# A change to a kernel

A Trainium2 kernel in Tile. Each change is traced through the code before it is run; then its result is given, and at the end why.

## The inputs

From the reference program:

~~~python
D_MODEL = 1024
BATCH = 1
SEQ = 512
DEPTH = 2
N_MIXERS = 2
N_A = (DEPTH + 1) // 2
N_B = DEPTH // 2
M_HEADS = 8
M_QK_DIM = 64
M_V_DIM = D_MODEL // M_HEADS
M_CHUNK = 64
M_F_BIAS_LO = 3.0
M_F_BIAS_HI = 6.0
M_IN_WIDTH = 2 * M_HEADS * M_QK_DIM + 2 * D_MODEL + 4 * M_HEADS
DILATED_GROUPS = ((128, 1), (512, 4), (2048, 16))
N_GROUPS = len(DILATED_GROUPS)
A_HEADS = 8
A_HEAD_DIM = D_MODEL // A_HEADS
A_IN_WIDTH = N_GROUPS * 3 * A_HEADS * A_HEAD_DIM
ROPE_DIM = A_HEAD_DIM // 4
ROPE_THETA = 500000.0
NEG_INF = -1e30
FFN_HIDDEN = -(-(8 * D_MODEL) // (3 * 256)) * 256
PLE_DIM = 256
EPS = 1e-6
kernel_name = "hybrid_mlstm_dilated_attn_encoder"
_first_inputs = setup_inputs
_narrow_inputs = setup_inputs
~~~

The reference program's inputs, by name, type and shape:

~~~text
x: float32 [1, 512, 1024]
p: float32 [2, 1, 512, 256]
positions: int32 [1, 512]
norm_mix: float32 [2, 1024]
a_w_in: float32 [1, 1024, 3104]
a_gate_bias: float32 [1, 32]
a_head_norm: float32 [1, 8, 128]
a_w_out: float32 [1, 1024, 1024]
b_w_in: float32 [1, 1024, 9216]
b_w_out: float32 [1, 1024, 1024]
norm_ffn: float32 [2, 1024]
w_gate: float32 [2, 1024, 2816]
w_up: float32 [2, 1024, 2816]
w_down: float32 [2, 2816, 1024]
norm_ple: float32 [2, 1024]
ple_gate: float32 [2, 1024, 1024]
ple_proj: float32 [2, 256, 1024]
final_norm: float32 [1024]
~~~

## The kernel

This version passes the check below.

~~~python
import math
from contextlib import ExitStack
import numpy as np
import concourse.bass as bass
import concourse.tile as tile
from concourse import mybir
from concourse._compat import with_exitstack
from concourse.masks import make_identity
F32 = mybir.dt.float32
F32R = mybir.dt.float32r
I32 = mybir.dt.int32
AF = mybir.ActivationFunctionType
ALU = mybir.AluOpType
AX = mybir.AxisListType
PSUM = bass.MemoryType.PSUM
DRAM = bass.MemoryType.DRAM
S, D, P = 512, 1024, 128
KT = D // P
NH = 8
FF = 2816
JT = FF // P
EPS = 1e-6
NEG = -1e30
WST = 3
@with_exitstack
def encoder_kernel(
    ctx: ExitStack,
    tc: tile.TileContext,
    x: bass.AP,
    p: bass.AP,
    positions: bass.AP,
    norm_mix: bass.AP,
    a_w_in: bass.AP,
    a_gate_bias: bass.AP,
    a_head_norm: bass.AP,
    a_w_out: bass.AP,
    b_w_in: bass.AP,
    b_w_out: bass.AP,
    norm_ffn: bass.AP,
    w_gate: bass.AP,
    w_up: bass.AP,
    w_down: bass.AP,
    norm_ple: bass.AP,
    ple_gate: bass.AP,
    ple_proj: bass.AP,
    final_norm: bass.AP,
    out: bass.AP,
    stop: str = "",
    dbg=None,
):
    nc = tc.nc
    V, A, G, T = nc.vector, nc.scalar, nc.gpsimd, nc.tensor
    cst = ctx.enter_context(tc.tile_pool(name="cst", bufs=1))
    up = ctx.enter_context(tc.tile_pool(name="up", bufs=1))
    wp = ctx.enter_context(tc.tile_pool(name="wp", bufs=1))
    sm = ctx.enter_context(tc.tile_pool(name="sm", bufs=1))
    pp = ctx.enter_context(tc.tile_pool(name="pp", bufs=1, space=PSUM))
    dr = ctx.enter_context(tc.tile_pool(name="dr", bufs=1, space=DRAM))
    cnt = [0]
    def nm(s):
        cnt[0] += 1
        return f"{s}_{cnt[0]}"
    def ut(shape=(P, S), dt=F32, tag="u", bufs=62):
        return up.tile(list(shape), dt, tag=tag, name=nm(tag), bufs=bufs)
    def small(shape, tag, bufs=2, dt=F32):
        return sm.tile(list(shape), dt, tag=tag, name=nm(tag), bufs=bufs)
    def ps(tag="pj", shape=(P, S), bufs=3):
        return pp.tile(list(shape), F32, tag=tag, name=nm(tag), bufs=bufs)
    def f(t):
        return t.bitcast(F32)
    def a_tile(t, i):
        return t[:, i * P:(i + 1) * P]
    def b_tile(t, r):
        return t[:, r::4]
    def tok_b(t):
        return t.rearrange("p (u r) -> p r u", r=4)
    def b_ord(t):
        return t.rearrange("p (r u) -> p r u", r=4)
    def wload(src, r0, nk, c0, ncol=256):
        stg = wp.tile([P, KT, 256], F32, tag="wst", name=nm("wst"), bufs=WST)
        nc.sync.dma_start(
            stg[:, :nk, :ncol],
            src[r0:r0 + nk * P, c0:c0 + ncol].rearrange("(k p) c -> p k c", p=P))
        return stg
    def wsplit(src, shape, eng=V):
        hi = wp.tile(list(shape), F32R, tag="wh", name=nm("wh"), bufs=3)
        lo = wp.tile(list(shape), F32R, tag="wl", name=nm("wl"), bufs=3)
        A.copy(hi, src)
        eng.tensor_tensor(lo, src, f(hi), op=ALU.subtract)
        return hi, lo
    def wcols(stg, nk, c, eng=V):
        return wsplit(stg[:, :nk, c * P:(c + 1) * P], (P, nk, P), eng)
    def mm3(o, ah, al, bh, bl, start, stop_):
        T.matmul(o, ah, bh, start=start, stop=False)
        T.matmul(o, ah, bl, start=False, stop=False)
        T.matmul(o, al, bh, start=False, stop=stop_)
    ident = cst.tile([P, P], F32, name="ident")
    make_identity(nc, ident)
    ones = cst.tile([P, 1], F32, name="ones")
    V.memset(ones, 1.0)
    warm = small((P, 1), "warm", 1)
    A.copy(warm, ones)
    hT = [cst.tile([P, S], F32, name=f"hT{k}") for k in range(KT)]
    NW_MIX, NW_FFN, NW_PLE, NW_HEAD = 0, 16, 32, 48
    nrow, nrow2 = ut((16, P)), ut((40, P))
    nw = cst.tile([P, 56], F32, name="nw")
    def norm_cols(rows, c0):
        t = ps("s", (P, rows.shape[0]), 3)
        T.transpose(t, rows, ident[:rows.shape[0], :rows.shape[0]])
        V.tensor_copy(nw[:, c0:c0 + rows.shape[0]], t)
    xt = [[None] * 2 for _ in range(4)]
    for hf in range(2):
        for i in range(4):
            if 4 * hf + i == 2:
                nc.sync.dma_start(nrow, norm_mix.rearrange("l (k p) -> (l k) p", p=P))
            t = ut()
            nc.sync.dma_start(t, x[0, i * P:(i + 1) * P, hf * 512:(hf + 1) * 512])
            xt[i][hf] = t
    for idx, src in enumerate((norm_ffn, norm_ple)):
        nc.sync.dma_start(nrow2[16 * idx:16 * idx + 16, :], src.rearrange("l (k p) -> (l k) p", p=P))
    nc.sync.dma_start(nrow2[32:40, :], a_head_norm.rearrange("l k p -> (l k) p"))
    norm_cols(nrow, 0)
    class Norm:
        def __init__(self, wcol):
            self.wcol = wcol
            self.xh, self.xl = [], []
            self.q = None
            self.rcol = None
        def add(self, k, square=True):
            h = hT[k]
            w = nw[:, self.wcol + k:self.wcol + k + 1]
            hi, lo = ut(dt=F32R), ut(dt=F32R)
            A.activation(hi, h, AF.Copy, scale=w)
            V.scalar_tensor_tensor(lo, h, w, f(hi), op0=ALU.mult, op1=ALU.subtract)
            self.xh.append(hi)
            self.xl.append(lo)
            if square:
                self.square(k)
        def square(self, k):
            s = ut()
            A.activation(s, hT[k], AF.Square)
            if self.q is None:
                self.q = s
            else:
                (G if k < KT - 1 else V).tensor_tensor(self.q, self.q, s, op=ALU.add)
        def stats(self, btiles=False):
            sp = ps("s", (P, 8), 3)
            for i in range(4):
                T.matmul(sp[:, i:i + 1], a_tile(self.q, i), ones, start=True, stop=True)
                if btiles:
                    T.matmul(sp[:, 4 + i:5 + i], b_tile(self.q, i), ones, start=True, stop=True)
            self.rcol = rsqrt_cols(sp[:, :8 if btiles else 4], 8 if btiles else 4, 1.0 / D)
        def bcast(self, by_pe=False):
            if by_pe:
                bp = ps("s", (P, S), 3)
                for i in range(4):
                    T.matmul(bp[:, i * P:(i + 1) * P], self.rcol[:, i:i + 1].to_broadcast([P, P]), ident,
                             start=True, stop=True)
                self.rB = ut()
                V.tensor_copy(self.rB, bp)
                return
            d = dr.tile([S], F32, tag="rbd", name=nm("rbd"), bufs=2)
            nc.sync.dma_start(d.rearrange("(i p) -> p i", p=P), self.rcol[:, 0:4])
            self.rB = ut()
            nc.sync.dma_start(self.rB, d.partition_broadcast(P))
        def ra(self, i):
            return self.rcol[:, i:i + 1]
        def rb(self, r):
            return self.rcol[:, 4 + r:5 + r]
    nhalf = cst.tile([P, 8], F32, name="nhalf")
    G.memset(nhalf, -0.5)
    def rsqrt_cols(src, n, scale):
        ms = small((P, n), f"ms{n}")
        V.tensor_scalar(ms, src, scale, EPS, op0=ALU.mult, op1=ALU.add)
        r = small((P, n), f"rs{n}")
        t = small((P, n), f"rt{n}")
        G.tensor_tensor(r, ms, nhalf[:, :n], op=ALU.pow)
        G.tensor_tensor(t, r, r, op=ALU.mult)
        G.tensor_tensor(t, t, ms, op=ALU.mult)
        G.tensor_scalar(t, t, -0.5, 1.5, op0=ALU.mult, op1=ALU.add)
        G.tensor_tensor(r, r, t, op=ALU.mult)
        return r
    ssx = small((P, 2, 4), "ssx", 1)
    for hf in range(2):
        for i in range(4):
            t = ut()
            A.activation(t, xt[i][hf], AF.Square, accum_out=ssx[:, hf, i:i + 1])
    def done(tiles):
        for k, t in enumerate(tiles):
            nc.sync.dma_start(dbg[k * P:(k + 1) * P, :], t)
    NROW = 40
    keep = ut((NROW, S))
    G.memset(keep, 1.0)
    G.memset(keep[0:8].rearrange("p (i t) -> p i t", i=4)[:, :, 0:1], 0.0)
    G.memset(keep[32:40].rearrange("p (i t) -> p i t", i=4)[:, :, 127:128], 0.0)
    m = ut((NROW, S))
    c = ut((NROW, S))
    G.memset(m, 0.0)
    G.memset(c, 0.0)
    gs = cst.tile([NROW, 3, 4], F32, name="gs")
    G.memset(gs, 0.0)
    bm = ut()
    G.memset(bm, 0.0)
    n = Norm(NW_MIX)
    for k in range(KT):
        tp = ps("s", (P, S), 3)
        for r in range(4):
            T.transpose(tp[:, r * P:(r + 1) * P],
                        xt[r][k // 4][:, (k % 4) * P:(k % 4 + 1) * P], ident)
        V.tensor_copy(hT[k], tp)
        n.add(k, False)
        if k == 3:
            V.tensor_tensor(ssx[:, 0], ssx[:, 0], ssx[:, 1], op=ALU.add)
            n.rcol = rsqrt_cols(ssx[:, 0], 4, 1.0 / D)
    a_in = a_w_in[0]
    gsm = small((P, KT, 4, 8), "gsm", 1)
    nc.scalar.dma_start(gsm.rearrange("p k b c -> p k (b c)"),
                        a_in[:, 3072:3104].rearrange("(k p) c -> p k c", p=P))
    gst = wp.tile([P, KT, 256], F32, tag="wst", name="gst", bufs=WST)
    G.memset(gst[:, :, :P], 0.0)
    G.tensor_copy(gst[:, :, :P].rearrange("p k (b c) -> p k b c", b=4)[:, :, :, 0:8], gsm)
    gbias = cst.tile([NROW, 2], F32, name="gbias")
    G.memset(gbias, 0.0)
    for e in range(4):
        g0 = 32 * (e % 2)
        nc.scalar.dma_start(gbias[g0:g0 + 8, e // 2:e // 2 + 1],
                            a_gate_bias[:, 8 * e:8 * e + 8].rearrange("a e -> e a"))
    gh, gl = wcols(gst, KT, 0)
    gp = ps()
    for k in range(KT):
        mm3(gp, gh[:, k], gl[:, k], n.xh[k], n.xl[k], k == 0, k == KT - 1)
    n.bcast(by_pe=True)
    ig = ut((NROW, S))
    zf = ut((NROW, S))
    V.tensor_tensor(ig, gp[0:NROW], n.rB[0:NROW], op=ALU.mult)
    V.tensor_tensor(zf, gp[64:64 + NROW], n.rB[64:64 + NROW], op=ALU.mult)
    V.tensor_scalar(ig, ig, gbias[:, 0:1], None, op0=ALU.add)
    lf = ut((NROW, S))
    A.activation(lf, zf, AF.Abs, bias=gbias[:, 1:2])
    A.activation(lf, lf, AF.Exp, scale=-1.0)
    A.activation(lf, lf, AF.Ln, bias=1.0)
    V.tensor_scalar(zf, zf, gbias[:, 1:2], 0.0, op0=ALU.add, op1=ALU.min)
    V.tensor_tensor(lf, zf, lf, op=ALU.subtract)
    V.tensor_tensor_scan(c[0:8], keep[0:8], lf[0:8], 0.0, ALU.mult, ALU.add)
    V.tensor_tensor_scan(c[32:40, ::-1], keep[32:40, ::-1], lf[32:40, ::-1], 0.0, ALU.mult, ALU.add)
    V.tensor_tensor_scan(m[0:8], lf[0:8], ig[0:8], 0.0, ALU.add, ALU.max)
    V.tensor_tensor_scan(m[32:40, ::-1], lf[32:40, ::-1], ig[32:40, ::-1], 0.0, ALU.add, ALU.max)
    arow = ut((NROW, S))
    V.tensor_tensor(arow, c, m, op=ALU.subtract)
    ad = dr.tile([16, S], F32, name="ad")
    nc.sync.dma_start(ad[0:8], arow[0:8])
    nc.sync.dma_start(ad[8:16], arow[32:40])
    V.tensor_tensor(bm[0:NROW], ig, c, op=ALU.subtract)
    A.activation(bm[64:64 + NROW], m, AF.Exp, scale=-1.0)
    c4 = c.rearrange("p (i t) -> p i t", i=4)
    V.tensor_copy(gs[0:8, 0, :], c4[0:8, :, 127])
    V.tensor_copy(gs[32:40, 0, :], c4[32:40, :, 0])
    V.tensor_tensor(gs[0:8, 1, 0:3], gs[0:8, 0, 0:3], gs[0:8, 0, 1:4], op=ALU.add)
    V.tensor_tensor(gs[0:8, 2, 0:2], gs[0:8, 1, 0:2], gs[0:8, 0, 2:4], op=ALU.add)
    V.tensor_tensor(gs[32:40, 1, 1:4], gs[32:40, 0, 1:4], gs[32:40, 0, 0:3], op=ALU.add)
    V.tensor_tensor(gs[32:40, 2, 2:4], gs[32:40, 1, 2:4], gs[32:40, 0, 0:2], op=ALU.add)
    gx = ut((NROW, 12, NROW))
    V.tensor_tensor(gx, ident[:NROW, :NROW].unsqueeze(1).to_broadcast([NROW, 12, NROW]),
                    gs.rearrange("p d i -> p (d i)").unsqueeze(2).to_broadcast([NROW, 12, NROW]), op=ALU.mult)
    bcol = cst.tile([P, 5, 4, NROW], F32, name="bcol")
    amask = cst.tile([P, 2, P], F32, name="amask")
    G.memset(amask, 0.0)
    for d, sg in ((0, 1), (1, -1)):
        G.affine_select(out=amask[:, d, :], in_=amask[:, d, :], pattern=[[sg, P]], compare_op=ALU.is_ge,
                        fill=NEG, base=0, channel_multiplier=-sg)
    def rowload(src, c0, eng=V):
        stg = wload(src, 0, KT, c0)
        return [wsplit(stg[:, 4 * e:4 * e + 4, :], (P, 4, 256), eng) for e in range(2)]
    def rowproj(src, c0, xsl, evict, halves=None):
        halves = halves or rowload(src, c0)
        for i in range(4):
            o = ps("pj", (P, 256), 3)
            for k in range(KT):
                wh, wl = halves[k // 4]
                mm3(o, xsl(n.xh[k], i), xsl(n.xl[k], i), wh[:, k % 4], wl[:, k % 4], k == 0, k == KT - 1)
            evict(o, i)
    def pair_proj(pr):
        stg = wp.tile([P, KT, 256], F32, tag="wst", name=nm("wst"), bufs=WST)
        for e in range(2):
            nc.sync.dma_start(stg[:, :, e * P:(e + 1) * P],
                              a_in[:, 512 * e + P * pr:512 * e + P * pr + P].rearrange("(k p) c -> p k c", p=P))
        qk = []
        for e in range(2):
            wh, wl = wcols(stg, KT, e, V if pr else G)
            o = ps()
            for k in range(KT):
                mm3(o, wh[:, k], wl[:, k], n.xh[k], n.xl[k], k == 0, k == KT - 1)
            t = ut()
            V.tensor_tensor(t, o, n.rB, op=ALU.mult)
            for hh in range(2):
                own, oth = (slice(64 * g, 64 * g + 64) for g in (hh, 1 - hh))
                if e == 0:
                    hi, lo = ut(dt=F32R), ut(dt=F32R)
                    A.activation(hi[own], t[own], AF.Copy, scale=0.125)
                    A.activation(hi[oth], t[own], AF.Copy, scale=0.125)
                    V.scalar_tensor_tensor(lo[own], t[own], 0.125, f(hi[own]), op0=ALU.mult, op1=ALU.subtract)
                    V.scalar_tensor_tensor(lo[oth], t[own], 0.125, f(hi[own]), op0=ALU.mult, op1=ALU.subtract)
                    qk.append((hi, lo))
                else:
                    st = ut(dt=F32R)
                    A.copy(st[own], t[own])
                    V.tensor_tensor(st[oth], t[own], f(st[own]), op=ALU.subtract)
                    qk.append(st)
        vt = [ut((P, 2, P + 1)) for _ in range(4)]
        for i in range(4):
            G.memset(vt[i][:, :, P:P + 1], 1.0)
        rowproj(a_in, D + 256 * pr, a_tile, lambda o, i: A.activation(
            vt[i][:, :, 0:P], o.rearrange("p (h d) -> p h d", h=2), AF.Copy, scale=n.ra(i)),
            rowload(a_in, D + 256 * pr, V if pr else G))
        return qk, vt
    def gate_proj(pr):
        og = [ut((P, 2, 256)) for _ in range(2)]
        def o_evict(o, i):
            t = og[i // 2][:, i % 2]
            A.activation(t, o, AF.Sigmoid, scale=n.ra(i))
        rowproj(a_in, 2 * D + 256 * pr, a_tile, o_evict)
        return og
    late = {}
    def bcast_rows(h):
        rows = []
        for d in range(2):
            ab = ut()
            nc.sync.dma_start(ab, ad[8 * d + h].partition_broadcast(P))
            rows.append(ab.rearrange("p (i q) -> p i q", i=4))
        return rows
    mh, ml = [], []
    def mlstm_pair(pr, qk, vt):
        hs = [ut() for _ in range(2)]
        ssq = small((P, 2, 4), "ssq", 4)
        def weigh(hh):
            h = 2 * pr + hh
            rows = bcast_rows(h)
            (qh, ql), k = qk[hh], qk[2 + hh]
            pt = [[None] * 4, [None] * 4]
            for s in range(4):
                sp = ps("s", (P, S), 3)
                T.matmul(sp, k[:, s * P:(s + 1) * P], qh, start=True, stop=False)
                T.matmul(sp, k[:, s * P:(s + 1) * P], ql, start=False, stop=True)
                for d in range(2):
                    w = ut()
                    w4 = w.rearrange("p (i q) -> p i q", i=4)
                    e = 32 * d + h
                    late["pool"] = G.tensor_tensor(w4[:, s], rows[d][:, s], amask[:, d, :], op=ALU.add)
                    n_ = 3 - s if d == 0 else s
                    if n_:
                        js = slice(s + 1, 4) if d == 0 else slice(0, s)
                        g = bcol[:, 1:1 + n_, s, e] if d == 0 else bcol[:, n_:0:-1, s, e]
                        G.tensor_tensor(w4[:, js], rows[d][:, js], g.unsqueeze(2).to_broadcast([P, n_, P]), op=ALU.add)
                    lo, hi = (s * P, S) if d == 0 else (0, (s + 1) * P)
                    A.activation(w[:, lo:hi], w[:, lo:hi], AF.Exp, bias=bcol[:, 0, s, e:e + 1])
                    V.tensor_tensor(w[:, lo:hi], w[:, lo:hi], sp[:, lo:hi], op=ALU.mult)
                    pt[d][s] = w
            return pt
        def values_of(hh, pt):
            h = 2 * pr + hh
            for j in range(4):
                o = ps("o", (P, 2, P + 1), 2)
                for d in range(2):
                    ks = list(range(0, j + 1)) if d == 0 else list(range(j, 4))
                    for s in ks:
                        T.matmul(o[:, d, :], pt[d][s][:, j * P:(j + 1) * P], vt[s][:, hh, :],
                                 start=s == ks[0], stop=s == ks[-1])
                den = small((P, 2), "den", 4)
                V.scalar_tensor_tensor(den, o[:, :, P], -1.0, bcol[:, 4, j, h::32], op0=ALU.mult, op1=ALU.max)
                V.tensor_tensor(den, o[:, :, P], den, op=ALU.max)
                V.reciprocal(den, den)
                dst = hs[hh][:, j * P:(j + 1) * P]
                A.activation(dst, o[:, 0, 0:P], AF.Copy, scale=den[:, 0:1])
                V.scalar_tensor_tensor(dst, o[:, 1, 0:P], den[:, 1:2], dst, op0=ALU.mult, op1=ALU.add)
                sq = small((P, P), "sq", 2)
                A.activation(sq, dst, AF.Square, accum_out=ssq[:, hh, j:j + 1])
        pts = [weigh(0), weigh(1)]
        for hh in range(2):
            values_of(hh, pts[hh])
        return hs, ssq
    def finish_pair(pr, hs, ssq, og):
        rn = rsqrt_cols(ssq.rearrange("p h i -> p (h i)"), 8, 1.0 / P)
        for hh in range(2):
            h = 2 * pr + hh
            tp = ps("s", (P, S), 3)
            for j in range(4):
                dst = hs[hh][:, j * P:(j + 1) * P]
                V.scalar_tensor_tensor(dst, dst, rn[:, 4 * hh + j:4 * hh + j + 1],
                                       og[j // 2][:, j % 2, hh * P:hh * P + P], op0=ALU.mult, op1=ALU.mult)
                T.transpose(a_tile(tp, j), dst, ident)
            w = nw[:, NW_HEAD + h:NW_HEAD + h + 1]
            hi, lo = ut(dt=F32R), ut(dt=F32R)
            A.activation(hi, tp, AF.Copy, scale=w)
            V.scalar_tensor_tensor(lo, tp, w, f(hi), op0=ALU.mult, op1=ALU.subtract)
            mh.append(hi)
            ml.append(lo)
    first = pair_proj(0)
    norm_cols(nrow2, 16)
    bp = ps("s", (P, 4, P), 3)
    for i in range(4):
        T.transpose(bp[:, i, :], bm[:, i * P:(i + 1) * P], ident)
    A.copy(bcol[:, 0], bp[:, :, 0:NROW])
    A.copy(bcol[:, 4], bp[:, :, 64:64 + NROW])
    gb = ps("s", (P, 3, 4 * NROW), 3)
    T.matmul(gb.rearrange("p d e -> p (d e)"), ones[:NROW].to_broadcast([NROW, P]),
             gx.rearrange("p a b -> p (a b)"), start=True, stop=True)
    V.tensor_copy(bcol[:, 1:4].rearrange("p d i e -> p (d i e)"), gb.rearrange("p d e -> p (d e)"))
    cells = [mlstm_pair(pr, *(pair_proj(pr) if pr else first)) for pr in range(4)]
    ogs = [gate_proj(0)]
    for pr in range(4):
        if pr < 3:
            ogs.append(gate_proj(pr + 1))
        finish_pair(pr, *cells[pr], ogs[pr])
    def colproj(src, xh, xl, nk, evict, ncols):
        for c2 in range(ncols // 256):
            o = [ps(), ps()]
            for k0 in range(0, nk, KT):
                kn = min(KT, nk - k0)
                st = wload(src, k0 * P, kn, 256 * c2)
                for cc in range(2):
                    wh, wl = wcols(st, kn, cc)
                    for k in range(kn):
                        mm3(o[cc], wh[:, k], wl[:, k], xh[k0 + k], xl[k0 + k],
                            k0 + k == 0, k0 + k == nk - 1)
                    if k0 + kn == nk:
                        evict(o[cc], 2 * c2 + cc)
    def residual(nxt):
        def ev(o, k):
            V.tensor_tensor(hT[k], o, hT[k], op=ALU.add)
            nxt.add(k)
        return ev
    nf = Norm(NW_FFN)
    colproj(a_w_out[0], mh, ml, KT, residual(nf), D)
    if stop == "mix0":
        return done(hT)
    nf.stats()
    nf.bcast()
    def ffn(l, n, nxt, rows=True):
        ah, al = [], []
        for j2 in range(JT // 2):
            sg = wload(w_gate[l], 0, KT, 256 * j2)
            su = wload(w_up[l], 0, KT, 256 * j2)
            for cc in range(2):
                og_ = ps()
                wh, wl = wcols(sg, KT, cc)
                for k in range(KT):
                    mm3(og_, wh[:, k], wl[:, k], n.xh[k], n.xl[k], k == 0, k == KT - 1)
                gt = ut()
                V.tensor_tensor(gt, og_, n.rB, op=ALU.mult)
                A.activation(gt, gt, AF.Silu)
                ou = ps("o", (P, S), 2)
                wh, wl = wcols(su, KT, cc)
                for k in range(KT):
                    mm3(ou, wh[:, k], wl[:, k], n.xh[k], n.xl[k], k == 0, k == KT - 1)
                u = ut()
                V.tensor_tensor(u, ou, n.rB, op=ALU.mult)
                V.tensor_tensor(u, u, gt, op=ALU.mult)
                hi, lo = ut(dt=F32R), ut(dt=F32R)
                A.copy(hi, u)
                V.tensor_tensor(lo, u, f(hi), op=ALU.subtract)
                ah.append(hi)
                al.append(lo)
        pt = ple_in(l)
        colproj(w_down[l], ah, al, JT, residual(nxt), D)
        if rows:
            nxt.stats()
            nxt.bcast()
        return pt
    def ple_in(l):
        rows = []
        for r in range(4):
            t = ut((P, 256))
            nc.sync.dma_start(t, p[l, 0, r * P:(r + 1) * P, :])
            rows.append(t)
        ph, pl = [], []
        for k in range(2):
            tp = ps("s", (P, S), 3)
            for r in range(4):
                T.transpose(tp[:, r * P:(r + 1) * P], rows[r][:, k * P:(k + 1) * P], ident)
            hi, lo = ut(dt=F32R), ut(dt=F32R)
            A.copy(hi, tp)
            V.tensor_tensor(lo, tp, f(hi), op=ALU.subtract)
            ph.append(hi)
            pl.append(lo)
        return ph, pl
    def ple(l, n, nxt, pt):
        ph, pl = pt
        pend = {}
        def ev(o, k):
            t = ut()
            V.tensor_tensor(t, o, n.rB, op=ALU.mult)
            A.activation(t, t, AF.Sigmoid)
            c2, cc = k // 2, k % 2
            if cc == 0:
                pend["w"] = wload(ple_proj[l], 0, 2, 256 * c2)
            wh, wl = wcols(pend["w"], 2, cc)
            o2 = ps("s", (P, S), 3)
            for kk in range(2):
                mm3(o2, wh[:, kk], wl[:, kk], ph[kk], pl[kk], kk == 0, kk == 1)
            V.tensor_tensor(t, t, o2, op=ALU.mult)
            V.tensor_tensor(hT[k], t, hT[k], op=ALU.add)
            nxt.add(k)
        colproj(ple_gate[l], n.xh, n.xl, KT, ev, D)
        nxt.stats(btiles=True)
        nxt.bcast()
    with tc.issue_after(late["pool"].ins):
        ROPE = 32
        inv = (500000.0 ** (-np.arange(0, ROPE, 2, dtype=np.float64) / ROPE)).astype(np.float32)
        frow = small((1, 32), "frow", 1)
        for e in range(16):
            G.memset(frow[:, e::16], float(inv[e]))
        fps = ps("s", (32, 1), 3)
        T.matmul(fps, frow, ones[0:1, :], start=True, stop=True)
        fcol = small((32, 1), "fcol", 1)
        V.tensor_copy(fcol, fps)
        pi = ut((32, S), I32)
        nc.gpsimd.dma_start(pi, positions[0].partition_broadcast(32))
        ang = ut((32, S))
        V.tensor_copy(ang, pi)
        V.tensor_scalar(ang, ang, fcol, None, op0=ALU.mult)
        MAGIC = 1.5 * 2.0 ** 23
        C1 = 6.28125
        C2 = float(np.float32(np.round((2 * math.pi - C1) * 2 ** 21) / 2 ** 21))
        C3 = float(np.float32(2 * math.pi - C1 - C2))
        sgn = cst.tile([32, 1], F32, name="sgn")
        G.memset(sgn, 1.0)
        G.memset(sgn[0:16], -1.0)
        def trig(t, shift):
            kq = ut((32, S))
            V.tensor_scalar(kq, ang, 1.0 / (2 * math.pi), shift / (2 * math.pi), op0=ALU.mult, op1=ALU.add)
            V.tensor_scalar(kq, kq, MAGIC, None, op0=ALU.add)
            V.tensor_scalar(kq, kq, -MAGIC, None, op0=ALU.add)
            V.scalar_tensor_tensor(t, kq, -C1, ang, op0=ALU.mult, op1=ALU.add)
            V.scalar_tensor_tensor(t, kq, -C2, t, op0=ALU.mult, op1=ALU.add)
            V.scalar_tensor_tensor(t, kq, -C3, t, op0=ALU.mult, op1=ALU.add)
            if shift:
                V.tensor_scalar(t, t, shift, None, op0=ALU.add)
            lim = 3.1415925
            V.tensor_scalar(t, t, lim, -lim, op0=ALU.min, op1=ALU.max)
            A.activation(t, t, AF.Sin)
        RS = cst.tile([32, S], F32, name="RS")
        RC = cst.tile([P, S], F32, name="RC")
        trig(RS, 0.0)
        trig(RC[0:32], math.pi / 2)
        gA = cst.tile([P, 3, 2, P], F32, name="gA")
        G.memset(gA, 0.0)
        for e in range(3):
            blk = gA[:, e, 0]
            G.affine_select(out=blk, in_=blk, pattern=[[1, P]], compare_op=ALU.is_ge,
                            fill=NEG, base=64, channel_multiplier=-1)
            G.affine_select(out=blk, in_=blk, pattern=[[-1, P]], compare_op=ALU.is_ge,
                            fill=NEG, base=64, channel_multiplier=1)
            lf_, rt_ = gA[:, e, 1, 64:P], gA[:, e, 1, 0:64]
            if e == 0:
                G.memset(lf_, NEG)
            else:
                G.affine_select(out=lf_, in_=lf_, pattern=[[1, 64]], compare_op=ALU.is_ge,
                                fill=NEG, base=0, channel_multiplier=-1)
            if e == 2:
                G.memset(rt_, NEG)
            else:
                G.affine_select(out=rt_, in_=rt_, pattern=[[-1, 64]], compare_op=ALU.is_ge,
                                fill=NEG, base=64 - P, channel_multiplier=1)
        gB = cst.tile([P, 2, P], F32, name="gB")
        G.tensor_copy(gB[:, 0], gA[:, 0, 0])
        cls = small((4, P), "cls", 1)
        G.memset(cls, 1.0)
        G.affine_select(out=cls, in_=cls, pattern=[[0, 32], [1, 4]], compare_op=ALU.is_equal,
                        fill=0.0, base=0, channel_multiplier=-1)
        cps = ps("s", (P, P), 3)
        T.matmul(cps, cls, cls, start=True, stop=True)
        V.tensor_scalar(gB[:, 1], cps, -NEG, NEG, op0=ALU.mult, op1=ALU.add)
    def swap(src, nq, to_b):
        d = dr.tile([S, nq], F32, tag=f"swd{nq}", name=nm("swd"), bufs=3)
        va = d.rearrange("(i p) q -> p i q", p=P)
        vb = d.rearrange("(u r) q -> u r q", r=4)
        o = small((P, 4, nq), f"swo{nq}", 3)
        nc.sync.dma_start(va if to_b else vb, src)
        nc.sync.dma_start(o, vb if to_b else va)
        return o
    npl = Norm(NW_PLE)
    pt = ffn(0, nf, npl)
    if stop == "ffn0":
        return done(hT)
    n1 = Norm(NW_MIX + 8)
    ple(0, npl, n1, pt)
    if stop == "ple0":
        return done(hT)
    n = n1
    rB = n.rB
    V.scalar_tensor_tensor(RS, RS, sgn, rB[0:32], op0=ALU.mult, op1=ALU.mult)
    V.tensor_tensor(RC[0:32], RC[0:32], rB[0:32], op=ALU.mult)
    A.copy(RC[32:64], rB[32:64])
    A.copy(RC[64:P], rB[64:P])
    b_in = b_w_in[0]
    SC = P ** -0.5
    def col(g, s, h):
        return ((g * 3 + s) * NH + h) * P
    def rope_evict(o, dst, b_layout):
        view = tok_b if b_layout else (lambda t: t)
        V.tensor_tensor(dst, view(o), view(RC), op=ALU.mult)
        sh = ut((32, S))
        V.stream_shuffle(sh, o[0:32], [(e + 16) % 32 for e in range(32)])
        G.tensor_tensor(sh, sh, RS, op=ALU.mult)
        G.tensor_tensor(dst[0:32], dst[0:32], view(sh), op=ALU.add)
    def values(pr):
        vs = []
        for g in range(3):
            t = [ut((P, 2, 256)) for _ in range(2)]
            scl = n.ra if g == 0 else n.rb
            rowproj(b_in, col(g, 2, 2 * pr), a_tile if g == 0 else b_tile, lambda o, i: A.activation(
                t[i // 2][:, i % 2], o, AF.Copy, scale=scl(i)))
            vs.append([t[i // 2][:, i % 2] for i in range(4)])
        t = [ut((P, 2, 256)) for _ in range(2)]
        side = [t[i // 2][:, i % 2] for i in range(4)]
        for i in range(4):
            if i < 3:
                G.tensor_copy(side[i][0:64], vs[0][i + 1][0:64])
            else:
                G.memset(side[i][0:64], 0.0)
            if i > 0:
                G.tensor_copy(side[i][64:P], vs[0][i - 1][64:P])
            else:
                G.memset(side[i][64:P], 0.0)
        vs.append(side)
        return vs
    def qk_head(h):
        res = {}
        for g in range(3):
            for s in range(2):
                c0 = col(g, s, h)
                stg = wp.tile([P, KT, 256], F32, tag="wst", name=nm("wst"), bufs=WST)
                nc.sync.dma_start(stg[:, :, :P], b_in[:, c0:c0 + P].rearrange("(k p) c -> p k c", p=P))
                wh, wl = wcols(stg, KT, 0)
                o = ps("o", (P, S), 2) if h == 0 and g + s == 1 else ps()
                for k in range(KT):
                    mm3(o, wh[:, k], wl[:, k], n.xh[k], n.xl[k], k == 0, k == KT - 1)
                if g == 0 and s == 1:
                    t = ut()
                    rope_evict(o, t, False)
                    t4 = t.rearrange("p (i t) -> p i t", i=4)
                    kh, kl = ([ut((P, 2, 256), F32R) for _ in range(2)] for _ in range(2))
                    for b, i0, ni, c0, w, i1, c1 in ((0, 0, 2, 0, P, 0, 0), (1, 0, 2, 0, P, 2, 0),
                                                     (0, 0, 2, P, 64, 1, 0), (1, 0, 1, P, 64, 3, 0),
                                                     (0, 1, 1, 192, 64, 0, 64), (1, 0, 2, 192, 64, 1, 64)):
                        d = (slice(None), slice(i0, i0 + ni), slice(c0, c0 + w))
                        z = t4[:, i1:i1 + ni, c1:c1 + w]
                        A.copy(kh[b][d], z)
                        G.tensor_tensor(kl[b][d], z, f(kh[b][d]), op=ALU.subtract)
                    for kk in (kh, kl):
                        G.memset(f(kk[1])[:, 1, P:192], 0.0)
                        G.memset(f(kk[0])[:, 0, 192:256], 0.0)
                    t = (kh, kl)
                elif g == 0:
                    t = ut()
                    rope_evict(o, t, False)
                    hi, lo = ut(dt=F32R), ut(dt=F32R)
                    A.copy(hi, t)
                    V.tensor_tensor(lo, t, f(hi), op=ALU.subtract)
                    t = (hi, lo)
                else:
                    t = ut()
                    rope_evict(o, b_ord(t), True)
                res[g, s] = t
        return res
    def scores(qk):
        pA = [ut((P, 2, 256)) for _ in range(2)]
        pB = [ut((P, 2, 256)) for _ in range(2)]
        mx = small((P, 2, 4), "mx", 2)
        st = small((P, 4, 2), "st", 2)
        dB = small((P, 4), "dB", 2)
        ng = small((P, 2, 4), "ng", 2)
        (qh, ql), (kh, kl) = qk[0, 0], qk[0, 1]
        for i in range(4):
            o = ps("s", (P, 256), 3)
            mm3(o, a_tile(qh, i), a_tile(ql, i), kh[i // 2][:, i % 2], kl[i // 2][:, i % 2], True, True)
            e = 0 if i == 0 else (2 if i == 3 else 1)
            V.tensor_tensor_reduce(pA[i // 2][:, i % 2], o, gA[:, e].rearrange("p s t -> p (s t)"),
                                   1.0, -3e38, ALU.add, ALU.max, mx[:, 0, i:i + 1])
        for r in range(4):
            o = ps("s", (P, 256), 3)
            for g in (1, 2):
                T.matmul(o[:, (g - 1) * P:g * P], qk[g, 0][:, r * P:(r + 1) * P],
                         qk[g, 1][:, r * P:(r + 1) * P], start=True, stop=True)
            V.tensor_tensor_reduce(pB[r // 2][:, r % 2], o, gB.rearrange("p s q -> p (s q)"),
                                   1.0, -3e38, ALU.add, ALU.max, mx[:, 1, r:r + 1])
        V.tensor_scalar(ng, mx, -SC, None, op0=ALU.mult)
        V.tensor_copy(st[:, :, 0], ng[:, 0])
        for i in range(4):
            A.activation(pA[i // 2][:, i % 2], pA[i // 2][:, i % 2], AF.Exp, bias=ng[:, 0, i:i + 1],
                         scale=SC, accum_out=st[:, i, 1:2])
            A.activation(pB[i // 2][:, i % 2], pB[i // 2][:, i % 2], AF.Exp, bias=ng[:, 1, i:i + 1],
                         scale=SC, accum_out=dB[:, i:i + 1])
        so = swap(st, 2, True)
        e2 = small((P, 2, 4), "e2", 2)
        mn = small((P, 4), "mn", 2)
        V.tensor_tensor(mn, so[:, :, 0], ng[:, 1], op=ALU.min)
        V.tensor_tensor(e2[:, 0], so[:, :, 0], mn, op=ALU.subtract)
        V.tensor_tensor(e2[:, 1], ng[:, 1], mn, op=ALU.subtract)
        A.activation(e2, e2, AF.Exp, scale=-1.0)
        dn = small((P, 2, 4), "dn", 2)
        V.tensor_tensor(dn[:, 0], e2[:, 0], so[:, :, 1], op=ALU.mult)
        V.tensor_tensor(dn[:, 1], e2[:, 1], dB, op=ALU.mult)
        V.tensor_tensor(dn[:, 0], dn[:, 0], dn[:, 1], op=ALU.add)
        V.reciprocal(dn[:, 0], dn[:, 0])
        V.tensor_tensor(e2, e2, dn[:, 0:1].to_broadcast([P, 2, 4]), op=ALU.mult)
        sa = swap(e2[:, 0].unsqueeze(2), 1, False)
        aA = sa[:, :, 0]
        for b in range(2):
            V.tensor_tensor(pA[b], pA[b], aA[:, 2 * b:2 * b + 2].unsqueeze(2).to_broadcast([P, 2, 256]),
                            op=ALU.mult)
            V.tensor_tensor(pB[b], pB[b], e2[:, 1, 2 * b:2 * b + 2].unsqueeze(2).to_broadcast([P, 2, 256]),
                            op=ALU.mult)
        return pA, pB
    def attend(pr, probs, vs):
        o = [ps("o", (P, S), 2) for _ in range(2)]
        def turned(e, bi):
            src, sel = probs[e][bi // 2], bi % 2
            tp = ps("s", (P, S), 3)
            for i in range(4):
                T.transpose(tp[:, i * P:(i + 1) * P], src[i // 2][:, i % 2, sel * P:(sel + 1) * P], ident)
            pt = ut()
            if bi % 2:
                V.tensor_copy(pt, tp)
            else:
                A.copy(pt, tp)
            return pt
        def product(e, bi, pt):
            vv = vs[(0, 3, 1, 2)[bi]]
            for i in range(4):
                T.matmul(a_tile(o[e], i) if bi < 2 else b_tile(o[e], i), vv[i][:, e * P:(e + 1) * P],
                         pt[:, i * P:(i + 1) * P], start=bi == 0 and i == 0, stop=bi == 3 and i == 3,
                         skip_group_check=True)
        todo = []
        for bi in range(4):
            for e in range(2):
                todo.append((e, bi, turned(e, bi)))
                if len(todo) > 3:
                    product(*todo.pop(0))
        for t in todo:
            product(*t)
        for e in range(2):
            hi, lo = ut(dt=F32R), ut(dt=F32R)
            A.copy(hi, o[e])
            V.tensor_tensor(lo, o[e], f(hi), op=ALU.subtract)
            mh.append(hi)
            ml.append(lo)
    mh, ml = [], []
    for pr in range(NH // 2):
        qks = [qk_head(2 * pr + e) for e in range(2)]
        pr_ = [scores(qk) for qk in qks]
        vs = values(pr)
        attend(pr, pr_, vs)
    nf = Norm(NW_FFN + 8)
    colproj(b_w_out[0], mh, ml, KT, residual(nf), D)
    if stop == "mix1":
        return done(hT)
    nf.stats()
    nf.bcast()
    npl = Norm(NW_PLE + 8)
    pt = ffn(1, nf, npl, rows=False)
    if stop == "ffn1":
        return done(hT)
    n = npl
    ph, pl = pt
    fnb = []
    for hf in range(2):
        t = ut()
        nc.sync.dma_start(t, final_norm[hf * 512:(hf + 1) * 512].partition_broadcast(P))
        fnb.append(t)
    def rows_load(src, r0, nk, hf):
        stg = wp.tile([P, 4, 512], F32, tag="wst", name=nm("wst"), bufs=WST)
        nc.sync.dma_start(stg[:, :nk], src[r0:r0 + nk * P, hf * 512:(hf + 1) * 512].rearrange("(k p) c -> p k c", p=P))
        return stg[:, :nk]
    def pair_split(src):
        hi, lo = wsplit(src, (P, 2, 512))
        return [(hi[:, k], lo[:, k]) for k in range(2)]
    def tile_split(src, nk):
        parts = []
        for k in range(nk):
            hi, lo = ut(dt=F32R), ut(dt=F32R)
            A.copy(hi, src[:, k])
            V.tensor_tensor(lo, src[:, k], f(hi), op=ALU.subtract)
            parts.append((hi, lo))
        return parts
    pw = [pair_split(rows_load(ple_proj[1], 0, 2, 0))]
    st = [rows_load(ple_gate[1], 512 * e, 4, 0) for e in range(2)]
    gw = [pair_split(st[0][:, 0:2]) + pair_split(st[0][:, 2:4]) + tile_split(st[1], 4)]
    ss = small((P, 4, 3), "ss", 1)
    mss = small((P, 4), "mslast", 1)
    hs = [[] for _ in range(4)]
    for hf in range(2):
        for i in range(4):
            ms, hh = mss[:, i:i + 1], hs[i]
            parts = 2 if hf == 1 and i == 3 else 1
            w = 512 // parts
            o2 = ps("s", (P, S), 3)
            for k in range(2):
                mm3(o2, a_tile(ph[k], i), a_tile(pl[k], i), *pw[hf][k], k == 0, k == 1)
            tp = ps("o", (P, S), 2)
            o = [ps("pj", (P, w), 3) for _ in range(parts)]
            t, sq = ut(), ut()
            def turn():
                for k in range(4):
                    T.transpose(tp[:, k * P:(k + 1) * P], a_tile(hT[4 * hf + k], i), ident)
            if parts == 2:
                turn()
            for c in range(parts):
                for k in range(KT):
                    if k == KT - 1 and parts == 1:
                        turn()
                    wh, wl = gw[hf][k]
                    cs = slice(w * c, w * c + w)
                    mm3(o[c], a_tile(n.xh[k], i), a_tile(n.xl[k], i), wh[:, cs], wl[:, cs], k == 0, k == KT - 1)
            if n.rcol is None:
                n.stats()
            for c in range(parts):
                cs = slice(w * c, w * c + w)
                A.activation(t[:, cs], o[c], AF.Sigmoid, scale=n.ra(i))
                V.tensor_tensor(t[:, cs], t[:, cs], o2[:, cs], op=ALU.mult)
                V.tensor_tensor(t[:, cs], t[:, cs], tp[:, cs], op=ALU.add)
                e = hf + c
                A.activation(sq[:, cs], t[:, cs], AF.Square, accum_out=ss[:, i, e:e + 1])
                V.tensor_scalar(ms, ss[:, i, e:e + 1], ms if e else D * EPS, None, op0=ALU.add)
            V.tensor_tensor(t, t, fnb[hf], op=ALU.mult)
            hh.append(t)
            if hf == 0:
                if i == 0:
                    pw.append(tile_split(rows_load(ple_proj[1], 0, 2, 1), 2))
                    gw.append([])
                    for e in range(2):
                        gw[1] += tile_split(rows_load(ple_gate[1], 512 * e, 4, 1), 4)
                continue
            r, nt = small((P, 1), "rlast", 2), small((P, 1), "ntlast", 2)
            G.tensor_tensor(r, ms, nhalf[:, 0:1], op=ALU.pow)
            V.tensor_scalar(nt, r, r, ms, op0=ALU.mult, op1=ALU.mult)
            V.tensor_scalar(nt, nt, -0.5 * 32, 1.5 * 32, op0=ALU.mult, op1=ALU.add)
            V.tensor_tensor(r, r, nt, op=ALU.mult)
            for e in range(2):
                if e:
                    V.tensor_scalar(hh[e], hh[e], r, None, op0=ALU.mult)
                else:
                    A.activation(hh[e], hh[e], AF.Copy, scale=r)
                nc.sync.dma_start(out[0, i * P:(i + 1) * P, e * 512:(e + 1) * 512], hh[e])
_INS = ['x', 'p', 'positions', 'norm_mix', 'a_w_in', 'a_gate_bias', 'a_head_norm', 'a_w_out', 'b_w_in',
        'b_w_out', 'norm_ffn', 'w_gate', 'w_up', 'w_down', 'norm_ple', 'ple_gate', 'ple_proj', 'final_norm']
_OUTS = [((1, 512, 1024), 'float32')]
def kernel(**inputs):
    import numpy as _np
    import concourse.bacc as _bacc
    import concourse.tile as _tile
    from concourse import mybir as _mybir
    from concourse.bass_utils import run_bass_kernel_spmd as _run
    nc = _bacc.Bacc("TRN2", target_bir_lowering=False, num_devices=1)
    arrays, args = {}, []
    for name in _INS:
        a = _np.ascontiguousarray(inputs[name])
        arrays[f"in_{name}_dram"] = a
        args.append(nc.dram_tensor(f"in_{name}_dram", a.shape, _mybir.dt.from_np(a.dtype), kind="ExternalInput").ap())
    for i, (shape, dtype) in enumerate(_OUTS):
        dt = _mybir.dt.from_np(_np.dtype(dtype))
        args.append(nc.dram_tensor(f"out_{i}_dram", shape, dt, kind="ExternalOutput").ap())
    with _tile.TileContext(nc) as tc:
        encoder_kernel(tc, *args)
    r = _run(nc, [arrays], core_ids=[0])
    got = tuple(r.results[0][f"out_{i}_dram"] for i in range(len(_OUTS)))
    return got[0]
~~~

## The check

Each version is built for the chip and then run in the instruction-level simulator with its race detector on. The run must end, and the outputs must be finite and agree with the reference within bounds. A version can fail by a data race, a semaphore race, a deadlock, NaN or inf, wrong values, a read of memory that it has not written, or a refusal by the build. The simulator fills memory that was never written with NaN and refuses most reads of bytes that still belong to an earlier tile. Tile gives a tile its slot at its first write; tiles of one tag take their slots in the order in which the code first writes them, while other ready work may be reordered; a deadlock over slots is found when the kernel is built.

## Change 1, to the kernel above

~~~diff
--- before.py
+++ after.py
@@ -60,7 +60,7 @@
     def nm(s):
         cnt[0] += 1
         return f"{s}_{cnt[0]}"
-    def ut(shape=(P, S), dt=F32, tag="u", bufs=62):
+    def ut(shape=(P, S), dt=F32, tag="u", bufs=61):
         return up.tile(list(shape), dt, tag=tag, name=nm(tag), bufs=bufs)
     def small(shape, tag, bufs=2, dt=F32):
         return sm.tile(list(shape), dt, tag=tag, name=nm(tag), bufs=bufs)
@@ -121,9 +121,11 @@
     nc.sync.dma_start(nrow2[32:40, :], a_head_norm.rearrange("l k p -> (l k) p"))
     norm_cols(nrow, 0)
     class Norm:
-        def __init__(self, wcol):
+        def __init__(self, wcol, btiles=False):
             self.wcol = wcol
             self.xh, self.xl = [], []
+            self.btiles = btiles
+            self.bh, self.bl = [], []
             self.q = None
             self.rcol = None
         def add(self, k, square=True):
@@ -134,6 +136,12 @@
             V.scalar_tensor_tensor(lo, h, w, f(hi), op0=ALU.mult, op1=ALU.subtract)
             self.xh.append(hi)
             self.xl.append(lo)
+            if self.btiles:
+                bh, bl = ut(dt=F32R), ut(dt=F32R)
+                A.activation(b_ord(bh), tok_b(h), AF.Copy, scale=w)
+                V.scalar_tensor_tensor(b_ord(bl), tok_b(h), w, f(b_ord(bh)), op0=ALU.mult, op1=ALU.subtract)
+                self.bh.append(bh)
+                self.bl.append(bl)
             if square:
                 self.square(k)
         def square(self, k):
@@ -271,13 +279,14 @@
     def rowload(src, c0, eng=V):
         stg = wload(src, 0, KT, c0)
         return [wsplit(stg[:, 4 * e:4 * e + 4, :], (P, 4, 256), eng) for e in range(2)]
-    def rowproj(src, c0, xsl, evict, halves=None):
+    def rowproj(src, c0, evict, halves=None, parts=None):
         halves = halves or rowload(src, c0)
+        xh, xl = parts or (n.xh, n.xl)
         for i in range(4):
             o = ps("pj", (P, 256), 3)
             for k in range(KT):
                 wh, wl = halves[k // 4]
-                mm3(o, xsl(n.xh[k], i), xsl(n.xl[k], i), wh[:, k % 4], wl[:, k % 4], k == 0, k == KT - 1)
+                mm3(o, a_tile(xh[k], i), a_tile(xl[k], i), wh[:, k % 4], wl[:, k % 4], k == 0, k == KT - 1)
             evict(o, i)
     def pair_proj(pr):
         stg = wp.tile([P, KT, 256], F32, tag="wst", name=nm("wst"), bufs=WST)
@@ -309,7 +318,7 @@
         vt = [ut((P, 2, P + 1)) for _ in range(4)]
         for i in range(4):
             G.memset(vt[i][:, :, P:P + 1], 1.0)
-        rowproj(a_in, D + 256 * pr, a_tile, lambda o, i: A.activation(
+        rowproj(a_in, D + 256 * pr, lambda o, i: A.activation(
             vt[i][:, :, 0:P], o.rearrange("p (h d) -> p h d", h=2), AF.Copy, scale=n.ra(i)),
             rowload(a_in, D + 256 * pr, V if pr else G))
         return qk, vt
@@ -318,7 +327,7 @@
         def o_evict(o, i):
             t = og[i // 2][:, i % 2]
             A.activation(t, o, AF.Sigmoid, scale=n.ra(i))
-        rowproj(a_in, 2 * D + 256 * pr, a_tile, o_evict)
+        rowproj(a_in, 2 * D + 256 * pr, o_evict)
         return og
     late = {}
     def bcast_rows(h):
@@ -582,7 +591,7 @@
     pt = ffn(0, nf, npl)
     if stop == "ffn0":
         return done(hT)
-    n1 = Norm(NW_MIX + 8)
+    n1 = Norm(NW_MIX + 8, btiles=True)
     ple(0, npl, n1, pt)
     if stop == "ple0":
         return done(hT)
@@ -592,24 +601,28 @@
     V.tensor_tensor(RC[0:32], RC[0:32], rB[0:32], op=ALU.mult)
     A.copy(RC[32:64], rB[32:64])
     A.copy(RC[64:P], rB[64:P])
+    RSb = cst.tile([32, S], F32, name="RSb")
+    RCb = cst.tile([P, S], F32, name="RCb")
+    A.copy(b_ord(RCb), tok_b(RC))
+    G.tensor_copy(b_ord(RSb), tok_b(RS))
     b_in = b_w_in[0]
     SC = P ** -0.5
     def col(g, s, h):
         return ((g * 3 + s) * NH + h) * P
     def rope_evict(o, dst, b_layout):
-        view = tok_b if b_layout else (lambda t: t)
-        V.tensor_tensor(dst, view(o), view(RC), op=ALU.mult)
+        rs, rc = (RSb, RCb) if b_layout else (RS, RC)
+        V.tensor_tensor(dst, o, rc, op=ALU.mult)
         sh = ut((32, S))
         V.stream_shuffle(sh, o[0:32], [(e + 16) % 32 for e in range(32)])
-        G.tensor_tensor(sh, sh, RS, op=ALU.mult)
-        G.tensor_tensor(dst[0:32], dst[0:32], view(sh), op=ALU.add)
+        G.tensor_tensor(sh, sh, rs, op=ALU.mult)
+        G.tensor_tensor(dst[0:32], dst[0:32], sh, op=ALU.add)
     def values(pr):
         vs = []
         for g in range(3):
             t = [ut((P, 2, 256)) for _ in range(2)]
             scl = n.ra if g == 0 else n.rb
-            rowproj(b_in, col(g, 2, 2 * pr), a_tile if g == 0 else b_tile, lambda o, i: A.activation(
-                t[i // 2][:, i % 2], o, AF.Copy, scale=scl(i)))
+            rowproj(b_in, col(g, 2, 2 * pr), lambda o, i: A.activation(
+                t[i // 2][:, i % 2], o, AF.Copy, scale=scl(i)), parts=(n.xh, n.xl) if g == 0 else (n.bh, n.bl))
             vs.append([t[i // 2][:, i % 2] for i in range(4)])
         t = [ut((P, 2, 256)) for _ in range(2)]
         side = [t[i // 2][:, i % 2] for i in range(4)]
@@ -633,8 +646,9 @@
                 nc.sync.dma_start(stg[:, :, :P], b_in[:, c0:c0 + P].rearrange("(k p) c -> p k c", p=P))
                 wh, wl = wcols(stg, KT, 0)
                 o = ps("o", (P, S), 2) if h == 0 and g + s == 1 else ps()
+                xh, xl = (n.xh, n.xl) if g == 0 else (n.bh, n.bl)
                 for k in range(KT):
-                    mm3(o, wh[:, k], wl[:, k], n.xh[k], n.xl[k], k == 0, k == KT - 1)
+                    mm3(o, wh[:, k], wl[:, k], xh[k], xl[k], k == 0, k == KT - 1)
                 if g == 0 and s == 1:
                     t = ut()
                     rope_evict(o, t, False)
@@ -660,7 +674,7 @@
                     t = (hi, lo)
                 else:
                     t = ut()
-                    rope_evict(o, b_ord(t), True)
+                    rope_evict(o, t, True)
                 res[g, s] = t
         return res
     def scores(qk):
~~~

### Trace

1. Hunks in order.
- `ut`: default `bufs` of tag `u` goes from 62 to 61.
- `Norm.__init__`: a `btiles` flag and the lists `bh`, `bl`.
- `Norm.add`: with the flag, two more `u` tiles per k, written by ScalarE and VectorE in b order.
- `rowproj`: the slicer argument goes; operands come from `parts` or `n.xh, n.xl`, sliced with `a_tile`.
- `pair_proj`, `gate_proj`: call sites follow the new signature.
- `n1 = Norm(NW_MIX + 8, btiles=True)`: only this norm sets the flag.
- New `cst` tiles `RSb`, `RCb`, 2048 bytes per partition each; `rope_evict` picks tables instead of views.
- `values`, `qk_head`: groups 1 and 2 use `n.bh, n.bl`; the rope destination becomes plain `t`.

2. Is the b order consistent? `b_ord(bh)` views column r*128+u as (r, u), and `tok_b(h)` views token 4u+r as (r, u). So `bh[:, r*128+u]` holds token 4u+r. `a_tile(bh, r)` is columns r*128 to r*128+127, the same tokens as the old `b_tile(xh, r)`, and `scl = n.rb` still indexes residue r. In `qk_head` the PSUM result is now in b order. `RCb` and `RSb` are filled through the same pair of views, so factors and tokens match. `scores` still reads `qk[g, 0][:, r * P:(r + 1) * P]`. Values agree.

3. Are the new operands legal and written before use? `A.activation(b_ord(bh), tok_b(h), ...)` is SBUF to SBUF with free-dimension strides and partitions in dim 0. The subtraction reads `f(b_ord(bh))` after that write. `G.tensor_copy(b_ord(RSb), tok_b(RS))` touches SBUF only. `RCb` is copied after `A.copy(RC[64:P], rB[64:P])`, the last write of `RC`, and `RSb` after the `RS` update. Nothing unwritten is read.

4. Does it fit SBUF? The largest `u` tile is 512 fp32, 2048 bytes. With small tiles rounded to 32 bytes:
- `cst`: ident 512, ones 32, hT 16384, nw 224, nhalf 32, gs 64, gbias 32, bcol 3200, amask 1024, sgn 32, RS and RC 4096, gA 3072, gB 1024, new 4096: 33824.
- `up`: 61*2048 = 124928.
- `wp`: 3*8192 + 3*4096 + 3*4096 = 49152.
- `sm`: warm and ssx 64, six rsqrt tags 384, gsm 1024, ssq and den 256, sq 1024, frow 128, fcol 32, cls 512, swo 192, seven pairs 448, tail 224: 4288.

The total is 212192. The Trainium skill's SBUF page gives about 208 KiB usable, 212992. It fits with some hundreds of bytes left, and with 62 slots it would not.

5. Are 61 `u` slots enough outside attention? In `ffn`, at the last `cc`, `ah` and `al` hold 42, `n.xh/xl` 16, `rB` 1, `gt` 1: 60. The `ou` matmuls then end the life of the 16 before `u` is written. In `mlstm_pair` at pr = 3: 16 norm tiles, 6 older `hs`, 2 new, 6 `qk`, 4 `vt`, 16 weights, 2 rows: about 52. Both fit.

6. `ple(0)` now builds four tiles per k. At k = 6: `npl` 16, `rB` 1, `ph/pl` 4, `n1` 14+14, `q` 1, `s` 1: 51. At k = 7 the `npl` tiles have had their last matmul. No shortage here.

7. Attention: what stays live over a pair? `xh, xl` (16) are read until `values(3)` at g = 0, and `bh, bl` (16) until `values(3)` at g = 2. `attend` appends two tiles per head to `mh, ml`, four per pair, all held for the final `colproj(b_w_out[0], ...)`. The loop runs `qks = [qk_head(2 * pr + e) for e in range(2)]` for both heads before any `scores`. One head keeps `hi, lo` (2), `kh, kl` (2+2), and four tiles for g = 1, 2: 10. While the last group is roped, `t` and `sh` coexist, so the two heads peak at 19+1+1 = 21.
- pr = 0: 32+0+21 = 53.
- pr = 2: 32+8+21 = 61, exactly full.
- pr = 3: 32+12+21 = 65, against 61.

8. Walk through pr = 3. After head 6: 32+12+10 = 54. Head 7, g0 s0: `t` 55, `sh` 56, `hi, lo` 58, back to 56. g0 s1: `t` 57, `sh` 58, then `sh` dies and `kh, kl` make 61; `t` dies, 60. g1 s0: `t` takes slot 61, and `V.stream_shuffle(sh, ...)` is the first write of a 62nd live tile.

9. Can reordering free something first? Tag `s` is unused in `qk_head`, so head 6's `scores` matmuls for i = 0, 1, 2 can run early into the three `s` slots. i = 0, 1 are the only readers of head 6's `kh[0], kl[0]`, so two slots come free. This corrects step 8: the count is 58 before g1 s0. Then g1 s0 goes 59, 60, back to 59; g1 s1 goes 60, 61, back to 60; g2 s0 puts `t` at 61, and its `sh` needs a 62nd.

10. Can more be freed then? The matmul for i = 3 needs a fourth `s` slot, hence the reduce that writes `pA`. `pA` is a `u` tile whose first write comes after this `sh` in code order, so it cannot overtake. `qh, ql, kh[1], kl[1]` therefore stay. The other head 6 tiles wait on later `s` tiles. `xh, xl` are released only after all g = 0 projections in `values(3)`, whose evictions write later `u` tiles. `bh, bl` are also needed by head 7's own g2 s1, and `mh, ml` by the final projection. `t` itself is a result. Every holder waits behind the blocked `sh`, which waits for a holder: a cycle.

11. Was this room present before? Without `bh, bl` the pr = 3 peak was 16+12+21 = 49 of 62. The sixteen added long-lived tiles cause the shortage.

12. Weighing: layout, legality and space close. The finding is the `u` tag at pr = 3, where even the most favourable order needs a 62nd slot of 61. It holds on every schedule and would be met when the kernel is built, before any value exists. The forecast is a deadlock over slots.

Verdict before the run: it deadlocks (chance of passing: 6 in 100).

### Result

The version deadlocked.

~~~text
DeadlockException: Deadlock detected!
Tile s_1662_9687 (needed by I-9688, InstMatmult from kernel.py::94) is waiting for a slot of tag 's' of pool 'pp' (bufs=3); all of that tag's slots are held by s_1659_9672, s_1660_9677, s_1661_9682.
Tile u_1644_9623 (needed by I-9624, InstStreamShuffle from kernel.py::616) is waiting for a slot of tag 'u' of pool 'up' (bufs=61); all of that tag's slots are held by u_1189_6956, u_1190_6957, u_1191_6960, u_1192_6961, u_1376_8060, u_1377_8061, u_1378_8064, u_1379_8065, u_1563_9164, u_1564_9165, u_1565_9168, u_1566_9169, u_1573_9209, u_1574_9210, u_1582_9251, u_1584_9253, u_1589_9301, u_1595_9338, u_1601_9375, u_1607_9412, u_1615_9455, u_1616_9456, u_1623_9496, u_1624_9497, u_1625_9498, u_1626_9499, u_1631_9547, u_1637_9584, u_1643_9621, u_906_5417, u_907_5418, u_908_5421, u_909_5422, u_917_5 [cut]
Tile wst_1769_10353 (needed by I-10354, InstDMACopy from kernel.py::81) is waiting for a slot of tag 'wst' of pool 'wp' (bufs=3); all of that tag's slots are held by wst_1710_9938, wst_1721_10054, wst_1756_10278.
Tile wh_1713_9944 (needed by I-9946, InstTensorCopy from kernel.py::88) is waiting for a slot of tag 'wh' of pool 'wp' (bufs=3); all of that tag's slots are held by wh_1700_9824, wh_1702_9828, wh_1711_9940.
Tile pj_1705_9858 (needed by I-9859, InstMatmult from kernel.py::94) is waiting for a slot of tag 'pj' of pool 'pp' (bufs=3); all of that tag's slots are held by pj_1642_9596, pj_1648_9633, pj_1704_9832.
If the tiles on a line above must be live at the same time, raise bufs= for their tag or give some of them another tag.
  line 877, in kernel: with _tile.TileContext(nc) as tc:
~~~

## Trying a fix

Steps 9 and 10 found this. The stuck `u_1644_9623` is the 62nd live tile: the printed holders are 12 of `mh`/`ml` and 17 of heads 6 and 7; the cut rest likely holds the other 32. `s_1662_9682`'s successor, `s_1662_9687`, is step 10's fourth score tile.

~~~diff
--- before.py
+++ after.py
@@ -762,6 +762,5 @@
     mh, ml = [], []
     for pr in range(NH // 2):
-        qks = [qk_head(2 * pr + e) for e in range(2)]
-        pr_ = [scores(qk) for qk in qks]
+        pr_ = [scores(qk_head(2 * pr + e)) for e in range(2)]
         vs = values(pr)
         attend(pr, pr_, vs)
~~~

Scoring head 6 first turns its 10 tiles into 4. At pair 3, head 7 then peaks at 32+12+4+11 = 59, its scores at 60, and `values` at 60. `attend` at pair 2 reaches at most 32+8+8+8+4 = 60. All fit 61, and SBUF space is unchanged. Only order moves, so values should agree. The thin margin and any later fault hidden by the deadlock remain the risk. Chance of passing: 88 in 100.

The patched version passed the check.

The pass confirms that 61 slots suffice with one head scored at a time; the patched version was not run on a chip. The patch cures the fault, keeps every line of the change, and gives up letting head 7's projections take slots before head 6's `pA`, `pB`. "`s_1662_9682`" is a misquote: the holder is `s_1661_9682`. "Cut rest" guesses at the 32; four are printed. The 60s for head 7's scores and for `values` are upper bounds: head 7's `kh[0]`, `kl[0]` can be released before the second `pA` tile is written, and `xh`, `xl` die after g = 0.

## Why change 1 failed

The deciding rule is the check's: tiles of one tag are first written in the order in which the code writes them, so a blocked first write can be freed only by work that needs no later tile of that tag. Before the change `bh` and `bl` did not exist, and both heads could be projected ahead of any `scores` with 13 of 62 slots to spare. The `wst`, `wh` and `pj` waits are likely consequences.

On a chip. The build stops while the instructions are being ordered, so no program exists and nothing reaches a chip.

The trace in hindsight. Steps 7, 9 and 10 decided it, and they hold.

One number is false. Step 8, "`hi, lo` 58": `A.copy(hi, t)` waits for the add that last reads `sh`, so `sh` is gone and 54 + 3 = 57. The following 56 stands.

The totals in steps 4 (212192 bytes), 6 and 11 recount the same. The first result settles the slot question. The patched version leaves the layout lines as they were and passes, which bears out the order and value claims of steps 2 and 3.

To carry over. When a change keeps a second copy of operands alive across a loop whose results also accumulate, count the live tiles of that tag at the last trip. Include the early reads that other tags' slots allow, and check that, where the tag is full, some holder can be released without a later tile of that tag.
